# A change to a kernel

A Trainium2 kernel in raw Bass. Each change is traced through the code before it is run; then its result is given, and at the end why.

## The inputs

From the reference program:

~~~python
D_MODEL = 1024
BATCH = 1
SEQ = 512
DEPTH = 1
SSD_EXPAND = 2
D_SSD = SSD_EXPAND * D_MODEL
SSD_HEADDIM = 64
SSD_HEADS = D_SSD // SSD_HEADDIM
SSD_GROUPS = 8
SSD_STATE = 128
SSD_CONV = 4
SSD_CHUNK = 128
D_XBC = D_SSD + 2 * SSD_GROUPS * SSD_STATE
POOL_WINDOWS = (2, 4, 8, 16)
POOL_GROUPS = len(POOL_WINDOWS)
D_POOL = D_MODEL
POOL_GDIM = D_POOL // POOL_GROUPS
N_BRANCHES = 2
SPLIT_OFFSETS = (D_SSD, D_SSD + D_XBC, D_SSD + D_XBC + SSD_HEADS, D_SSD + D_XBC + SSD_HEADS + D_POOL)
D_IN_PROJ = D_SSD + D_XBC + SSD_HEADS + D_POOL + N_BRANCHES * D_MODEL
N_EXPERTS = 64
TOP_K = 8
N_EXPERT_GROUPS = 8
EXPERTS_PER_GROUP = N_EXPERTS // N_EXPERT_GROUPS
TOPK_GROUPS = 4
D_EXPERT = 256
D_SHARED = 256
ROUTED_SCALE = 2.5
MOE_BLOCK = 128
N_ADA = 6
EPS = 1e-6
DEPTH_2 = 2
N_A = DEPTH_2 // 2
N_B = DEPTH_2 - N_A
PLE_DIM = 256
RWKV_HEAD = 64
RWKV_HEADS = D_MODEL // RWKV_HEAD
DECAY_LORA = 64
ICLR_LORA = 64
GN_EPS = 64e-5
DIFF_HEAD = 64
ROPE_DIMS = DIFF_HEAD // 4
def setup_inputs(seed=0):
    out = dict(first_inputs(seed))
    for name, value in second_inputs(seed + 1).items():
        if name != "x":
            out[name + "_2"] = value
    return out
def setup_inputs(seed=0):
    import zlib
    import numpy as np
    out = dict(_drawn_inputs(seed))
    spreads = {}
    factors = {'D_skip': 3.647,
     'ssd_norm_g': 2.738,
     'pool_scale': 2.736,
     'norm_post_2': 3.162,
     'a_lnx_g_2': 3.975,
     'a_lnx_b_2': 2.958,
     'kv_norm_2': 3.965,
     'b_subln_2': 7.096,
     'ple_norm_2': 3.332}
    for name, (base, spread) in spreads.items():
        noise = np.random.default_rng([zlib.crc32(name.encode()), seed]).standard_normal(out[name].shape)
        drawn = base * np.exp(spread * noise) if base else spread * noise
        out[name] = jnp.asarray(drawn.astype(out[name].dtype))
    for name, factor in factors.items():
        out[name] = (out[name] * factor).astype(out[name].dtype)
    return out
~~~

## The kernel

This version passes the check below. Parts that the changes do not touch are left out, as marked.

~~~python
import numpy as np
import concourse.bass as bass
from concourse import mybir
F32 = mybir.dt.float32
I32 = mybir.dt.int32
ALU = mybir.AluOpType
ACT = mybir.ActivationFunctionType
AX = mybir.AxisListType
ds = bass.ds
P, T, D, KD, NT = 128, 512, 1024, 8, 4
HEAD = 64
E_ALL, F_E = 64, 256
# ... lines 13 to 17 left out
class Signal:
    def __init__(self, nc, book, name, by=1, first=0):
        self.sem, self.book, self.name, self.by, self.n = nc.alloc_semaphore(name), book, name, by, 0
        self.known = book.setdefault(name, {})
        self.named = {}
    def tick(self, *key):
        self.n += self.by
        if key:
            assert key not in self.named, (self.name, key)
            self.named[key] = self.n
        return self.sem, self.by
    def at(self, *key):
        if key not in self.named and key not in self.known:
            self.book.setdefault("unknown", set()).add((self.name, key))
        return self.sem, self.named.get(key, self.known.get(key, 1))
    def now(self):
        return self.sem, self.n
    def all(self):
        return self.sem, self.known.get("all", 1)
# ... lines 37 to 40 left out
class Steps:
    def __init__(self, K, name):
        make = lambda e: K.new_signal(f"{name}_{e}", 1)
        self.pe, self.act, self.dve, self.pool = make("products"), make("activations"), make("vectors"), make("pool")
FIRST = 4096
class Turns(Signal):
    first = FIRST
    def at(self, key, i):
        return self.sem, self.first + self.named.get((key,), self.known.get((key,), self.by)) + i * self.known.get("all", self.by)
    def now(self, i):
        return self.sem, self.first + self.n + i * self.known.get("all", self.by)
class TurnSteps:
    def __init__(self, K):
        self.pe, self.act, self.dve = K.new_turns("turn_products", 1), K.new_turns("turn_activations", 1), K.new_turns("turn_vectors", 1)
SPANS = ((0, 128), (0, 96), (96, 128), (0, 64), (64, 128), (0, 32), (32, 64))
def const_table():
    parts, cols = [], {}
    def put(name, a):
        a = np.asarray(a, np.float32)
        cols[name] = (sum(x.shape[1] for x in parts), a.shape[1])
# ... lines 61 to 63 left out
    wide = np.ones((P, 1))
    put("ident", r == c)
    put("ones", np.ones((P, P)))
    first = sum(x.shape[1] for x in parts)
# ... lines 68 to 108 left out
    return np.concatenate(parts, axis=1), cols, first, small
# ... lines 110 to 117 left out
class Weights:
    N = 6
    def __init__(self, K):
        self.K, self.next = K, 0
        self.slots = [K.sb(f"weights{n}", [P, 2048]) for n in range(self.N)]
        self.arrived = [K.new_signal(f"weights{n}_arrived") for n in range(self.N)]
        self.last = K.book.setdefault("weights_last", {})
    def take(self, n):
        self.next += n
        return self.next - n
    def tile(self, i, rows, cols):
        return self.slots[i % self.N][:, 0:rows * cols].rearrange("p (k n) -> p k n", n=cols)
    def tick(self, i):
        return self.arrived[i % self.N].tick(i)
    def here(self, i):
        return self.arrived[i % self.N].at(i)
    def left(self, i, signal):
        self.last[i] = signal.name
        return signal.tick("w", i)
    def gone(self, i):
        signal = next((s for s in self.K.signals if s.name == self.last.get(i - self.N)), self.arrived[0])
        return signal.at("w", i - self.N)
class Kernel:
    def __init__(self, nc, book):
        self.nc, self.book, self.signals = nc, book, []
        self.psum = nc.alloc_psum_tensor("psum_all", [P, 8, 512], F32)
        self.held = [None] * 8
        self.W = Weights(self)
        self.consts = self.sb("const_cols", [P, CONST_SMALL])
        self.vec = self.sb("vector_cols", [P, VEC_COLS])
        self.h = self.sb("h", [P, KD, T])
        self.u = self.sb("u", [P, KD, T])
        self.sq_both = self.sb("sq", [P, 2 * T])
        self.sq = [self.sq_both[:, n * T:n * T + T] for n in range(2)]
        self.rstd = self.sb("rstd", [P, T])
        self.mod = self.sb("mod", [P, 48])
        self.c_act = self.sb("c_act", [P, KD])
        self.ada = [self.sb(f"ada_sums{n}", [P, 256]) for n in range(2)]
        self.stat = self.sb("stat", [P, 64])
        self.eps, self.logs, self.log_at = self.stat[:, 24:28], self.stat[:, 40:60], 0
        self.join_w2, self.join_gain = self.stat[:, 8:16], self.stat[:, 28:36]
        self.BIG = 28000
        self.big = self.sb("big", [P, self.BIG])
        self.big_at = 0
    def sb(self, name, shape, dt=F32):
        return self.nc.alloc_sbuf_tensor(name, shape, dt)
    def new_signal(self, name, by=16):
# ... lines 165 to 167 left out
    def new_turns(self, name, by=16, first=FIRST):
        s = Turns(self.nc, self.book, name, by)
        s.first = first
        if first:
            self.nc.sync.sem_inc(s.sem, first)
        self.signals.append(s)
        return s
    def carve(self, *shape):
        n = int(np.prod(shape))
        a = self.big[:, self.big_at:self.big_at + n]
        self.big_at += n
        assert self.big_at <= self.BIG, self.big_at
        if len(shape) == 2:
            return a.rearrange("p (a b) -> p a b", b=shape[1])
        if len(shape) == 3:
            return a.rearrange("p (a b c) -> p a b c", b=shape[1], c=shape[2])
        return a
# ... lines 185 to 187 left out
    def col(self, name, k=0, n=1):
        a = VEC_AT[name] + k
        return self.vec[:, a:a + n]
    def bank(self, b, signal, *key):
        if self.held[b] is not None:
            s, k = self.held[b]
            self.nc.tensor.wait_ge(*s.at(*k))
        self.held[b] = signal, key
        return self.psum[:, b, :]
def load(K, i, view):
    if i >= K.W.N:
        K.nc.sync.wait_ge(*K.W.gone(i))
    K.nc.sync.dma_start(K.W.slots[i % K.W.N][:, 0:view.shape[-1]], view).then_inc(*K.W.tick(i))
def two_tiles(K, i, rows, n):
    return K.W.slots[i % K.W.N][:, 0:2 * rows * n].rearrange("p (a k n) -> p a k n", a=2, k=rows)
def products(pe, out, terms):
    for n, (lhsT, rhs) in enumerate(terms):
        last = pe.matmul(out, lhsT, rhs, start=n == 0, stop=n == len(terms) - 1)
    return last
def column_terms(w, j, src, rows=KD):
    return [(w[:, k, j * P:(j + 1) * P], src[:, k, :]) for k in range(rows)]
def transposes(K, pairs):
    for out, a in pairs:
        last = K.nc.tensor.transpose(out, a, K.c("ident")[0:a.shape[0], 0:a.shape[0]])
    return last
def tile(a, t):
    return a[:, t * P:(t + 1) * P]
# ... lines 215 to 221 left out
def pe_added_sum(K, q, name, last):
    pe = K.nc.tensor
    K.bank(7, q.act, name, "ln")
    pe.wait_ge(*q.dve.at(name, "added", last))
# ... lines 226 to 237 left out
def act_square_added(K, q, name, k, src):
# ... lines 239 to 241 left out
    act.activation(K.sq[k % 2][:, :], src, ACT.Square, scale=D ** -0.5).then_inc(*q.act.tick(name, "square", k))
def act_square(K, q, name, k, src):
# ... lines 244 to 246 left out
    act.activation(K.sq[k % 2][:, :], src, ACT.Square, scale=D ** -0.5).then_inc(*q.act.tick(name, "square", k))
def act_rstd(K, q, name):
# ... lines 249 to 253 left out
    act.activation(K.rstd[:, :], K.psum[:, 7, :], ACT.Ln, bias=K.eps[:, 0:1]).then_inc(*q.act.tick(name, "ln"))
    act.wait_ge(*q.act.now())
    act.activation(K.rstd[:, :], K.rstd[:, :], ACT.Exp, scale=-0.5).then_inc(*q.act.tick(name, "rstd"))
# ... lines 257 to 273 left out
    K.eps_here = q.dve.at("eps")
    act_rstd(K, q, "mix")
def dve_ada(K, q, s, i, after=None):
    dve, acc, w = K.nc.vector, K.ada[s % 2], K.W.tile(i, KD, 256)
    if after is not None:
        dve.wait_ge(*after)
    dve.wait_ge(*K.W.here(i))
    dve.tensor_scalar(acc[:, :], w[:, 0, :], K.c_act[:, 0:1], None, ALU.mult).then_inc(*q.dve.tick())
    for k in range(1, KD):
        dve.wait_ge(*q.dve.now())
        dve.scalar_tensor_tensor(acc[:, :], w[:, k, :], K.c_act[:, k:k + 1], acc[:, :], ALU.mult, ALU.add) \
            .then_inc(*(q.dve.tick() if k < KD - 1 else K.W.left(i, q.dve)))
def pe_ada(K, q, s, i, col):
    pe, acc = K.nc.tensor, K.ada[s % 2]
    pe.wait_ge(*q.dve.at("w", i))
    pe.matmul(K.psum[:, 6, col:col + 1], acc[:, 0:P], K.c("ones")[:, 0:1], start=True, stop=True)
    pe.matmul(K.psum[:, 6, col + 1:col + 2], acc[:, P:2 * P], K.c("ones")[:, 0:1], start=True, stop=True) \
        .then_inc(*q.pe.tick("ada", s))
# ... lines 292 to 296 left out
        at = 32 * (k % 4)
        ins = pe.matmul(K.psum[at:at + 32, b, 0:256], K.c_act[:, k:k + 1].to_broadcast([P, 32]), w[:, k, :],
                        start=k < 4, stop=k >= 4)
# ... lines 300 to 305 left out
    dve.tensor_scalar(K.ada[s % 2][:, :], K.psum[:, 4 + s % 2, 0:256], 1.0 / 32, None, ALU.mult).then_inc(*q.dve.tick("rows", s))
# ... lines 307 to 310 left out
        ins = pe.matmul(K.psum[:, 6, 2 * s + half:2 * s + half + 1], acc[:, half * P:half * P + P], K.c("ones")[:, 0:1],
                        start=True, stop=True)
# ... lines 313 to 338 left out
    dve.tensor_tensor(K.mod[:, 0:16], K.psum[:, 6, 0:16], K.col("b_ada", 0, 16), ALU.add) \
# ... lines 340 to 358 left out
class Ssd:
    def __init__(self, K):
        self.y = K.carve(16, T)
        self.headq, self.cdb = K.carve(4, NT, 32), K.carve(NT, 32)
        self.Dsk = K.carve(32)
        self.pre = [K.carve(T + 3) for _ in range(2)]
        self.post = [K.carve(4, T) for _ in range(2)]
        self.zs = [K.carve(NT, 256) for _ in range(2)]
        self.xs_tok, self.xdt, self.xdec = K.carve(NT, 256), K.carve(NT, 256), K.carve(NT, 256)
        self.B_tok, self.CB, self.prev = K.carve(NT, P), K.carve(NT, P), K.carve(NT, 256)
        self.ss, self.nss = K.carve(NT), K.carve(NT)
        at = K.big_at
        self.W, self.cs_all = K.carve(4, NT, P), K.carve(4, T)
        self.ytok, self.t1 = K.carve(NT, 256), K.carve(NT, 256)
        self.rows = K.big[0:32, at:at + 12 * T].rearrange("p (a b) -> p a b", b=T)
        self.scan = self.CB.rearrange("p a b -> p (a b)")
# ... lines 375 to 383 left out
        ins = pe.matmul(K.psum[0:32, 4, :], wt[:, k, :], K.u[:, k, :], start=k == 0, stop=k == KD - 1)
# ... lines 385 to 415 left out
    A = K.stat[0:32, 18:19]
# ... lines 417 to 577 left out
def ssd_act(K, X, q, qd, it, w0):
    act, b, f = K.nc.scalar, it, it + 1
    merge = lambda a: a.rearrange("p a b -> p (a b)")
    if b >= 0:
# ... lines 582 to 588 left out
        act.activation(merge(X.B_tok), K.psum[:, 6, :], ACT.Copy).then_inc(*q.act.tick("btok", b))
# ... lines 590 to 604 left out
    if b >= 0:
        act.wait_ge(*q.dve.at("ss", b))
        act.activation(X.nss, X.ss, ACT.Ln, scale=1.0 / 256, bias=K.eps[:, 0:1]).then_inc(*q.act.tick())
        act.wait_ge(*q.act.now())
        act.activation(X.nss, X.nss, ACT.Exp, scale=-0.5).then_inc(*q.act.tick("rstd", b))
    if f < 8:
        zs = X.zs[f % 2]
        act_silu(K, X, q, f, 3)
        for i in range(2):
            act.wait_ge(*(q.pe.at("Z", f, 0) if i == 0 else q.pe.at("w", w0 + 3 * f + 2)))
# ... lines 615 to 621 left out
def dve_conv(K, X, q, g, j):
# ... lines 623 to 626 left out
    dve.tensor_scalar(post, pre[:, 0:T], w(0), K.col("conv_b", c), ALU.mult, ALU.add).then_inc(*q.dve.tick())
# ... lines 628 to 631 left out
def ssd_dve(K, X, q, it):
# ... lines 633 to 672 left out
    if b >= 0:
        merge = lambda a: a.rearrange("p a b -> p (a b)")
        for i in range(2):
            two = slice(2 * i, 2 * i + 2)
            dve.wait_ge(*q.pe.at("Y", b, i))
# ... lines 678 to 688 left out
        dve.tensor_tensor(X.ytok, X.ytok, X.t1, ALU.add).then_inc(*q.dve.tick())
        dve.wait_ge(*q.dve.now())
        dve.wait_ge(*q.act.at("z", b, 1))
        dve.tensor_tensor(X.ytok, X.ytok, X.zs[b % 2], ALU.mult).then_inc(*q.dve.tick())
        dve.wait_ge(*q.dve.now())
        dve.tensor_tensor(X.t1, X.ytok, X.ytok, ALU.mult).then_inc(*q.dve.tick())
        dve.wait_ge(*q.dve.now())
        dve.tensor_reduce(X.ss, X.t1, AX.X, ALU.add).then_inc(*q.dve.tick("ss", b))
        dve.wait_ge(*q.act.at("rstd", b))
        dve.tensor_tensor(X.ytok, X.ytok, X.nss.unsqueeze(2).to_broadcast([P, NT, 256]), ALU.mult) \
# ... lines 699 to 713 stand in the diff
        load(K, w0 + 2 * gi + 1, A["t_pool"][gi])
PROJECT_BANK, MIX_BANK = (2, 0, 4, 2), (6, 0, 4, 6)
def pool_project_pe(K, q, gi, w0):
    pe, w = K.nc.tensor, K.W.tile(w0 + 2 * gi, KD, 256)
    pe.wait_ge(*K.W.here(w0 + 2 * gi))
    for j in range(2):
        b = PROJECT_BANK[gi] + j
        K.bank(b, q.act, "x", gi, j)
        products(pe, K.psum[:, b, :], column_terms(w, j, K.u)) \
            .then_inc(*(q.pe.tick("x", gi, 0) if j == 0 else K.W.left(w0 + 2 * gi, q.pe)))
def pool_pe(K, X, q, w0):
    pe = K.nc.tensor
    pool_project_pe(K, q, 2, w0)
    pool_project_pe(K, q, 3, w0)
    for gi in range(4):
        w = K.W.tile(w0 + 2 * gi + 1, 2, 256)
        pe.wait_ge(*K.W.here(w0 + 2 * gi + 1))
        for j in range(2):
# ... lines 732 to 738 stand in the diff
    for s in (before.pe, before.act, before.dve):
        act.wait_ge(*s.all())
    for n, win in enumerate(X.WINDOWS):
        at = CONST_COLS[f"inv{win}"][0]
        act.dma_start(X.inv[n], A["shape_consts"][:, at:at + T]).then_inc(*K.inv_in.tick(n))
    def copy_x(gi):
        for j in range(2):
            if gi >= 2:
                act.wait_ge(*q.dve.at("pooled", gi - 2, j))
            act.wait_ge(*(q.pe.at("x", gi, 0) if j == 0 else q.pe.at("w", w0 + 2 * gi)))
            act.activation(X.xp[gi % 2][j][:, X.PAD:], K.psum[:, PROJECT_BANK[gi] + j, :], ACT.Copy) \
                .then_inc(*q.act.tick("x", gi, j))
    def scale_mixed(gi):
        for j in range(2):
            act.wait_ge(*(q.pe.at("mixed", gi, 0) if j == 0 else q.pe.at("w", w0 + 2 * gi + 1)))
            act.activation(X.mixed[:, 2 * gi + j, :], K.psum[:, MIX_BANK[gi] + j, :], ACT.Copy,
                           scale=K.col("pool_scale", 2 * gi + j)).then_inc(*q.act.tick("mixed", gi, j))
    for gi in range(4):
        copy_x(gi)
    for gi in range(4):
        scale_mixed(gi)
def pool_dve(K, X, q, before, w0):
    dve, PAD = K.nc.vector, X.PAD
    for s in (before.pe, before.act, before.dve):
        dve.wait_ge(*s.all())
    for a in X.xp[0] + X.xp[1] + X.sums:
        dve.memset(a[:, 0:PAD], 0.0).then_inc(*q.dve.tick())
    for gi, win in enumerate(X.WINDOWS):
        for j in range(2):
            x = X.xp[gi % 2][j]
            cur, step, n = x, 1, 0
            dve.wait_ge(*q.act.at("x", gi, j))
            while step < win:
                nxt = X.sums[n % 2]
                dve.wait_ge(*q.dve.now())
                dve.tensor_tensor(nxt[:, PAD:], cur[:, PAD:], cur[:, PAD - step:PAD - step + T], ALU.add) \
                    .then_inc(*q.dve.tick())
                cur, step, n = nxt, 2 * step, n + 1
            other = X.sums[n % 2]
            dve.wait_ge(*q.dve.now())
            if j == 0:
# ... lines 780 to 840 stand in the diff
def residual_pe(K, X, q, before, w0):
    pe = K.nc.tensor
    pe.wait_ge(*before.dve.at("merged", KD - 1))
    for j in range(KD):
        w = w0 + j // 2
        if j % 2 == 0:
            pe.wait_ge(*K.W.here(w))
        K.bank(j % 4, q.dve, "h", j)
        products(pe, K.psum[:, j % 4, :], column_terms(K.W.tile(w, KD, 256), j % 2, X.merged)) \
            .then_inc(*(q.pe.tick("out", j) if j % 2 == 0 else K.W.left(w, q.pe)))
    pe_added_sum(K, q, "ffn", KD - 2)
    pe_last_sum(K, q, "ffn", KD - 1)
def residual_dve(K, q, before, w0):
    dve = K.nc.vector
    dve.wait_ge(*before.dve.at("mod"))
# ... lines 856 to 861 left out
    K.nc.vector.wait_ge(*q.act.at("ffn", "rstd"))
# ... lines 863 to 882 left out
BLOCKS = list(blocks())
# ... lines 884 to 895 left out
class Moe:
    TURN, AHEAD, RING, LEAD = 12, 8, 12, 6
    def __init__(self, K):
# ... lines 899 to 906 left out
        self.count, self.extra, self.upto, self.base, self.hot, self.hot2, self.one = (K.carve(E_ALL) for _ in range(7))
        self.minus, self.num, self.gx, self.wx = K.carve(1), K.carve(8), K.carve(NT), K.carve(NT)
        self.key, self.better, self.swap, self.order = K.carve(2), K.carve(E_ALL), K.carve(E_ALL), K.carve(E_ALL)
# ... lines 910 to 918 left out
        last = K.carve(D)
# ... lines 920 to 923 left out
    def part(self, r, n, rows, cols):
        return self.ring[LOAD_OF[r, n] % self.RING][:, 0:rows * cols].rearrange("p (k n) -> p k n", n=cols)
# ... lines 926 to 931 left out
def moe_sp(K, A, X, q, w0):
# ... lines 933 to 936 left out
    for t in range(NT):
        sp.wait_ge(*q.act.at("row", t, 1))
        sp.dma_start(K.u_rows[t * P:(t + 1) * P, :], X.x_rows[t]).then_inc(*K.u_stored.tick(t))
# ... lines 940 to 955 left out
def router_pe(K, X, q, qu, w):
    pe, wt = K.nc.tensor, K.W.tile(w, KD, E_ALL)
    pe.wait_ge(*K.W.here(w))
# ... lines 959 to 961 left out
        ins = pe.matmul(K.psum[half(k % 2), 5, :], wt[:, k, :], K.u[:, k, :], start=k < 2, stop=k >= KD - 2)
# ... lines 963 to 966 left out
        ins = pe.matmul(K.psum[:, 4, t * E_ALL:(t + 1) * E_ALL], tile(K.sq[0], t), K.c("eye64"), start=True, stop=True)
# ... lines 968 to 983 left out
def router_dve(K, X, q, before):
    dve, G = K.nc.vector, 8
    ts, tt = dve.tensor_scalar, dve.tensor_tensor
# ... lines 987 to 1003 left out
    other = X.gs.unsqueeze(2).to_broadcast([P, NT, G, G])
    this = X.gs.unsqueeze(3).to_broadcast([P, NT, G, G])
# ... lines 1006 to 1021 left out
    wide = lambda a: merge(a).unsqueeze(2).to_broadcast([P, NT * G, 8])
# ... lines 1023 to 1082 left out
        ins = pe.matmul(K.psum[:, 5, t * E_ALL:(t + 1) * E_ALL], tile(X.chosenT, t), X.swap[e], start=True, stop=True)
    ins.then_inc(*q.pe.tick("mine"))
    for t in range(NT):
        ins = pe.matmul(K.psum[:, 6, t * E_ALL:(t + 1) * E_ALL], tile(X.scoreT, t), X.swap[e], start=True, stop=True)
# ... lines 1087 to 1105 left out
def places_dve(K, X, q):
    dve = K.nc.vector
    ts, tt = dve.tensor_scalar, dve.tensor_tensor
# ... lines 1109 to 1115 left out
def extra_places_dve(K, X, q):
    dve = K.nc.vector
    ts, tt = dve.tensor_scalar, dve.tensor_tensor
# ... lines 1119 to 1141 left out
def select_dve(K, X, q, b):
    dve, n, parts = K.nc.vector, b % 2, BLOCKS[b]
# ... lines 1144 to 1146 left out
    for i, (r, first, start, end) in enumerate(parts):
# ... lines 1148 to 1157 left out
def list_dve(K, X, q, b):
    dve, info, rows, parts = K.nc.vector, X.info[b % X.TURN], K.rows[b % X.TURN], BLOCKS[b]
# ... lines 1160 to 1162 left out
    dve.tensor_copy(info[:, 0:2 + len(parts)], K.psum[:, 7, 0:2 + len(parts)]).then_inc(*q.dve.tick("rows", b))
    dve.wait_ge(*q.dve.now())
    dve.scalar_tensor_tensor(info[:, 6:7], info[:, 1:2], X.minus, info[:, 0:1], ALU.mult, ALU.add).then_inc(*q.dve.tick())
    for i, (_, _, start, end) in enumerate(parts[1:]):
# ... lines 1167 to 1170 left out
        for i, (_, _, start, end) in enumerate(parts):
# ... lines 1172 to 1204 left out
    for r, _, start, end in BLOCKS[b]:
# ... lines 1206 to 1208 left out
    pe, xT, bank = K.nc.tensor, X.xT[b % 2], b % 2
# ... lines 1210 to 1212 left out
        for r, _, _, _ in BLOCKS[b]:
# ... lines 1214 to 1247 left out
    for r, _, _, _ in BLOCKS[b]:
# ... lines 1249 to 1276 left out
def add_pool(K, X, q, e):
    pool, y, rows, parts = K.nc.gpsimd, X.y[e % len(X.y)], K.rows[e % X.TURN], BLOCKS[e]
# ... lines 1279 to 1288 left out
    pool.indirect_dma_start(K.total_rows, bass.IndirectOffsetOnAxis(ap=rows[:, n:n + 1], axis=0), y, None,
                            bounds_check=T - 1, oob_is_err=False, compute_op=ALU.add).then_inc(*K.added.tick(e))
    for i in range(1, len(parts)):
        pool.wait_ge(*(K.added_other.now() if K.added_other.n else K.cleared.at("all_in")))
        pool.indirect_dma_start(K.other_rows, bass.IndirectOffsetOnAxis(ap=rows[:, 2 + i:3 + i], axis=0), y, None,
                                bounds_check=T - 1, oob_is_err=False, compute_op=ALU.add) \
# ... lines 1295 to 1297 left out
def moe_pe(K, X, q, qu, w0):
    pe = K.nc.tensor
    wg, wu, wd = K.W.tile(w0 + 1, KD, F_E), K.W.tile(w0 + 2, KD, F_E), K.W.tile(w0 + 3, 2, D)
# ... lines 1301 to 1418 left out
def extra_dve_choose(K, X, q, i):
    dve = K.nc.vector
    ts, tt = dve.tensor_scalar, dve.tensor_tensor
# ... lines 1422 to 1445 left out
    dve, info, rows = K.nc.vector, X.info[0], K.rows[0]
# ... lines 1447 to 1464 left out
def extra_pe(K, X, q, i):
    pe, x, xT, s = K.nc.tensor, X.x_rows[0], X.xT[0], K.W.slots
    tiles = lambda n, rows, cols: s[n][:, 0:rows * cols].rearrange("p (k n) -> p k n", n=cols)
# ... lines 1468 to 1485 left out
        ins = products(pe, K.psum[:, 2 + half, :],
                       [(X.hidT[0][:, j, :], tiles(2, 2, D)[:, j, half * 512:half * 512 + 512]) for j in range(2)])
# ... lines 1488 to 1499 left out
    pool, rows = K.nc.gpsimd, K.rows[0]
    pool.wait_ge(*q.dve.at("rows", i))
    pool.sem_inc(K.waits_alone, 1)
    pool.indirect_dma_start(X.x_rows[0], None, K.u_rows, bass.IndirectOffsetOnAxis(ap=rows[:, 0:1], axis=0)) \
# ... lines 1504 to 1508 left out
    pool.indirect_dma_start(K.total_rows, bass.IndirectOffsetOnAxis(ap=rows[:, 1:2], axis=0), X.y[0], None,
                            compute_op=ALU.add).then_inc(*K.turn_added.tick("added"))
# ... lines 1511 to 1550 left out
    pe, rows = K.nc.tensor, slice(32 * (k % 4), 32 * (k % 4) + 32)
# ... lines 1552 to 1621 left out
class Inputs:
    def __init__(self, K):
        first = K.carve(KD, T)
        self.out = [K.carve(T) for _ in range(4)]
        self.dx = K.carve(KD, T)
        second, third = K.carve(KD, T), K.carve(KD, T)
        self.mix = {R_: second, K_: third, W_: first, A_: second, V_: third, G_: first}
        self.small = K.carve(T)
# ... lines 1630 to 1645 left out
        ins = pe.matmul(K.psum[:, j % 4, :], K.W.tile(w, KD, 256)[:, k, j % 2 * P:(j % 2 + 1) * P], X.mix[c][:, k, :],
                        start=k == 0, stop=k == KD - 1)
# ... lines 1648 to 1657 left out
    for first in (0, 4):
# ... lines 1659 to 1722 left out
    at = CONST_COLS["scan64"][0]
# ... lines 1724 to 1734 left out
def inputs_dve(K, X, q, before, w0):
# ... lines 1736 to 1743 left out
    def mixed(c, k):
# ... lines 1745 to 1772 left out
class Pairs:
    def __init__(self, K):
# ... lines 1775 to 1779 left out
        K.big_at = GATE_COLS + STORE_COLS
        self.ins, self.gate = [K.carve(5, T) for _ in range(2)], [K.carve(T) for _ in range(2)]
        self.scan, self.one_minus = K.carve(T), K.carve(KD)
        self.L, self.Em, self.Ep, self.En, self.kk, self.kk2, self.rl, self.k2 = (K.carve(T) for _ in range(8))
        self.be, self.ka, self.TaT = K.carve(T), K.carve(T), K.carve(T)
# ... lines 1785 to 1792 left out
        self.M, self.MT, self.N, self.NT, self.X, self.O16, self.O32, self.ak = spare[0:8]
# ... lines 1794 to 1845 left out
    K.nc.tensor.wait_ge(*q.dve.at("be", p))
# ... lines 1847 to 1983 left out
    pe, rows = K.nc.tensor, half(c % 2)
# ... lines 1985 to 1992 left out
        ins = pe.matmul(K.psum[rows, 4 + h, HEAD:P], al_rh(X, p, c)[half(h), 1, :], X.St[half(h), :], start=True, stop=True)
# ... lines 1994 to 1997 left out
    pe, n, rows, t = K.nc.tensor, p % 2, half(c % 2), c // 2
# ... lines 1999 to 2006 left out
        ins = pe.matmul(K.psum[half(h), 6, 0:HEAD], X.kat[n][rows, 2 * t + h, :], X.vt[n][rows, 2 * t + h, :], start=False, stop=True)
# ... lines 2008 to 2253 left out
    act.activation(X.Ep, X.L, ACT.Exp, scale=-SLOW).then_inc(*q.act.tick("Ep", p))
# ... lines 2255 to 2262 left out
    act.activation(X.En, X.L, ACT.Exp, scale=SLOW).then_inc(*q.act.tick("En", p))
# ... lines 2264 to 2268 left out
    act.activation(X.Em, X.Em, ACT.Exp, scale=-SLOW).then_inc(*q.act.tick("Em", p))
# ... lines 2270 to 2282 left out
    act.activation(X.rl, X.rl, ACT.Exp, scale=-0.5).then_inc(*q.act.tick("length", p))
# ... lines 2284 to 2348 left out
def mask_dve(K, X, q, p, name, key, dst, mask, part=None):
    dve, b = K.nc.vector, MIDDLE_BANK[name]
    dve.wait_ge(*q.pe.at(name, p))
    if part is None:
        src = K.psum[:, b:b + 2, 0:NT * HEAD].rearrange("p h (t n) -> p h t n", n=HEAD)
    else:
        src = K.psum[:, b:b + 2, :].rearrange("p h (t n) -> p h t n", n=P)[:, :, :, HEAD * part:HEAD * (part + 1)]
# ... lines 2356 to 2681 left out
class After:
    def __init__(self, K):
        self.out = K.carve(KD, T)
        self.pT = K.carve(2, T)
        self.sig = [K.carve(T) for _ in range(2)]
class EarlyOut:
    def __init__(self, K, q, w0, src, row_ready, banks):
        self.K, self.q, self.w0, self.src, self.row_ready, self.banks, self.made = K, q, w0, src, row_ready, banks, 0
    def pe(self, here, n):
        K, pe, cols = self.K, self.K.nc.tensor, len(self.banks)
# ... lines 2692 to 2706 left out
    def bank(self, j):
        return self.banks[j] if j < len(self.banks) else j % min(len(self.banks), 4)
# ... lines 2709 to 2716 left out
def after_pe(K, X, q, early, w0, more):
    pe = K.nc.tensor
    early.rest_pe()
    for j in range(len(early.banks), KD):
# ... lines 2721 to 2724 left out
        products(pe, K.psum[:, b, :], column_terms(K.W.tile(w, KD, 256), j % 2, early.src)) \
# ... lines 2726 to 2808 left out
class Attention:
    def __init__(self, K):
        self.o = K.carve(KD, T)
        self.hk = K.carve(KD, T)
        self.cos, self.sin = K.carve(T), K.carve(T)
        self.lq, self.lam = K.carve(4, HEAD), K.carve(8)
        self.q, self.k, self.v, self.gate = ([K.carve(T) for _ in range(2)] for _ in range(4))
        self.turned, self.of, self.sq = K.carve(T), K.carve(T), K.carve(T)
        self.probs = [K.carve(T) for _ in range(4)]
        self.pT = [K.carve(T) for _ in range(2)]
        self.st = K.carve(4, 2, 4)
# ... lines 2820 to 2970 left out
def attention_act(K, A, X, q, s, w0):
# ... lines 2972 to 2999 left out
    if front:
        act.wait_ge(*q.pe.at("w", w0 + 2 * f + 1))
        act.activation(X.v[f % 2], K.psum[:, 7, :], ACT.Copy).then_inc(*q.act.tick("v", f))
# ... lines 3003 to 3032 left out
def head_norm_dve(K, X, q, h):
    dve = K.nc.vector
    dve.wait_ge(*q.act.at("o rstd", h))
# ... lines 3036 to 3063 left out
def attention_start_act(K, A, X, q, before):
    act = K.nc.scalar
    for s in (before.pe, before.act, before.dve):
        act.wait_ge(*s.all())
# ... lines 3068 to 3074 left out
def attention_start_dve(K, X, q, before):
    dve = K.nc.vector
    for s in (before.pe, before.act, before.dve):
        dve.wait_ge(*s.all())
    for dst, name, at in ((K.u, "norm_pre_2", KD), (X.hk, "kv_norm_2", 0)):
        for k in range(KD):
            dve.scalar_tensor_tensor(dst[:, k, :], K.h[:, k, :], K.col(name, at + k), K.rstd[:, :], ALU.mult, ALU.mult) \
                .then_inc(*q.dve.tick("hk" if dst is X.hk else "u", k))
# ... lines 3083 to 3088 left out
    dve.tensor_tensor(lam[:, 2:3], lam[:, 1:2], lam[:, 0:1], ALU.subtract).then_inc(*q.dve.tick())
    dve.wait_ge(*q.dve.now())
    dve.tensor_scalar(lam[:, 2:3], lam[:, 2:3], LAM_INIT, None, ALU.subtract).then_inc(*q.dve.tick())
    dve.tensor_scalar(lam[:, 3:4], K.col("b_subln_2"), 1.0 - LAM_INIT, None, ALU.mult).then_inc(*q.dve.tick())
    dve.wait_ge(*q.dve.now())
    dve.wait_ge(*K.rope_in.at(1))
def first_mixer(K, A):
    q0, qd, q1, q2, q3, q4 = (Steps(K, n) for n in "start decay ssd pool comb mixed".split())
# ... lines 3097 to 3101 left out
    K.nc.scalar.wait_ge(*q0.dve.at("mod"))
# ... lines 3103 to 3111 left out
    for it in range(-1, 8):
        ssd_pe(K, X, q1, it, w, q2, w_pool)
        ssd_act(K, X, q1, qd, it, w)
        ssd_dve(K, X, q1, it)
        if it < 0:
            decay_pe_late(K, X, qd)
            decay_dve_late(K, X, qd)
            K.nc.vector.wait_ge(*qd.dve.now())
    K.big_at = 16 * T
    Y = X.y
    X = Pooling(K)
    pool_sp(K, A, w_pool)
# ... lines 3124 to 3137 stand in the diff
def experts(K, A, before):
    q, qx = Steps(K, "moe"), TurnSteps(K)
    K.big_at = 0
    X, w = Moe(K), K.W.take(4)
    moe_sp(K, A, X, q, w)
    moe_pe(K, X, q, before, w)
    moe_act(K, A, X, q, before, w)
    moe_dve(K, X, q, before, w)
# ... lines 3146 to 3148 left out
    w_inputs = K.W.take(INPUT_LOADS)
# ... lines 3150 to 3154 left out
def recurrence(K, A, before, w):
# ... lines 3156 to 3167 left out
    K.nc.vector.tensor_scalar(X.one_minus, K.col("a_k_a_2", 0, KD), -1.0, 1.0, ALU.mult, ALU.add).then_inc(*qp.dve.tick("one minus"))
# ... lines 3169 to 3176 left out
    for s in (qp.pe, qp.act, qp.dve):
        K.nc.sync.wait_ge(*s.all())
# ... lines 3179 to 3205 left out
def build_program(nc, A, out, book):
# ... lines 3207 to 3224 left out
    K.u_rows = nc.dram_tensor("u_rows", [T, D], F32, kind="Internal").ap()
# ... lines 3226 to 3245 left out
def kernel(**inputs):
    import concourse.bacc as bacc
    from concourse.bass_utils import run_bass_kernel_spmd
    a32 = {name: np.asarray(value, np.float32) for name, value in inputs.items()}
    def tiles(w, cols):
        k, n = w.shape
        return w.reshape(k // P, P, n // cols, cols).transpose(2, 1, 0, 3).reshape(n // cols, P, -1)
    def pairs(w1, w2):
        return np.concatenate([tiles(w1, P), tiles(w2, P)], axis=2)
    def experts(gate, up, down):
        one = lambda a, b, c: np.concatenate([tiles(a, F_E)[0], tiles(b, F_E)[0], tiles(c, D)[0]], axis=1)
        return np.concatenate([one(*e) for e in zip(gate, up, down)])
    w_in = a32["w_in"][0]
    columns = []
    for name, n in VECTORS:
        a = a32[name].reshape(-1)
        columns.append(np.pad(a, (0, n * P - a.size)).reshape(n, P).T)
    by_channel = lambda a: a.reshape(T, -1, P).transpose(2, 1, 0)
    arrays = {
        "vectors": np.concatenate(columns, axis=1), "shape_consts": CONSTS, "x_t": by_channel(a32["x"][0]),
        "p_t": np.stack([by_channel(a32["p_2"][n, 0]) for n in range(2)]),
        "t_ada": tiles(a32["w_ada"][0], 256), "t_z": tiles(w_in[:, 0:2048], 256), "t_x": tiles(w_in[:, 2048:4096], 256),
# ... lines 3268 to 3274 stand in the diff
        "t_rkvg": np.concatenate([tiles(w, 256) for w in a32["a_w_in_2"][0]]),
        "t_small": np.concatenate([tiles(a32[n][0], HEAD) for n in ("a_w1_2", "a_a1_2")]),
        "t_a_out": tiles(a32["a_w_out_2"][0], 256), "t_b_out": tiles(a32["b_w_out_2"][0], 256),
        "t_ple": np.concatenate([tiles(w, D) for w in a32["ple_w_2"]]),
        "t_ple_gate": np.concatenate([tiles(w, 256) for w in a32["ple_gate_2"]]),
        "t_qg": pairs(a32["b_w_in_2"][0][:, 0:D], a32["b_w_in_2"][0][:, D:2 * D]),
        "t_kv": pairs(a32["kv_w_2"][:, 0:D], a32["kv_w_2"][:, D:2 * D]),
    }
    for name in ("D_skip", "router_bias", "a_w2_2", "a_a2_2", "b_lambda_2"):
        arrays[f"in_{name}"] = a32[name]
# ... lines 3285 to 3294 left out
~~~

## The check

Each version is built for the chip and then run in the instruction-level simulator with its race detector on. The run must end, and the outputs must be finite and agree with the reference within bounds. A version can fail by a data race, a semaphore race, a deadlock, NaN or inf, wrong values, a read of memory that it has not written, or a refusal by the build. The simulator fills memory that was never written with NaN and refuses most reads of bytes that still belong to an earlier tile.

## Change 1, to the kernel above

~~~diff
--- before.py
+++ after.py
@@ -699,15 +699,102 @@
             .then_inc(*q.dve.tick("y", b))
     if f < 8:
         dve_conv(K, X, q, f, 3)
+HALF = T // 2
+class Rows:
+    def __init__(self, src, extra):
+        n = src.shape[1] // 2
+        self.a11, self.a21, self.a12, self.a22 = src[:, 0:n, 0:HALF], src[:, 0:n, HALF:T], src[:, n:2 * n, 0:HALF], src[:, n:2 * n, HALF:T]
+        self.s1, self.s2, self.s4 = extra
+        self.s3 = self.a21
+class Columns:
+    def __init__(self, b1, b2, extra):
+        n = b1.shape[1] // 2
+        self.b11, self.b21, self.b12, self.b22 = b1[:, 0:n, :], b1[:, n:2 * n, :], b2[:, 0:n, :], b2[:, n:2 * n, :]
+        self.t1, self.t2, self.t4 = (e.rearrange("p (k m) -> p k m", m=P) for e in extra)
+        self.t3 = self.b12
+def in_three(a, cols=None):
+    n = a.shape[1] // 3
+    parts = [a[:, i * n:(i + 1) * n] for i in range(3)]
+    return parts if cols is None else [x.rearrange("p (k t) -> p k t", t=cols) for x in parts]
+class Seven:
+    def __init__(self, K, banks):
+        self.banks = a, b, c = banks
+        self.r1 = K.psum[:, a, 0:HALF]
+        self.r4, self.r6 = K.psum[:, b, 0:HALF], K.psum[:, b, HALF:T]
+        self.r7, self.r5 = K.psum[:, c, 0:HALF], K.psum[:, c, HALF:T]
+def rows_dve(K, q, key, R, src_read=None):
+    dve, tt = K.nc.vector, K.nc.vector.tensor_tensor
+    tt(R.s1, R.a21, R.a22, ALU.add).then_inc(*q.dve.tick())
+    dve.wait_ge(*q.dve.now())
+    tt(R.s2, R.s1, R.a11, ALU.subtract).then_inc(*q.dve.tick())
+    dve.wait_ge(*q.dve.now())
+    tt(R.s4, R.a12, R.s2, ALU.subtract).then_inc(*q.dve.tick())
+    if src_read is not None:
+        dve.wait_ge(*src_read)
+    tt(R.s3, R.a11, R.a21, ALU.subtract).then_inc(*q.dve.tick("rows", key))
+def columns_dve(K, q, n, B):
+    tt = K.nc.vector.tensor_tensor
+    tt(B.t1, B.b12, B.b11, ALU.subtract).then_inc(*q.dve.tick())
+    K.nc.vector.wait_ge(*q.dve.now())
+    tt(B.t2, B.b22, B.t1, ALU.subtract).then_inc(*q.dve.tick())
+    tt(B.t3, B.b22, B.b12, ALU.subtract).then_inc(*q.dve.tick())
+    K.nc.vector.wait_ge(*q.dve.now())
+    tt(B.t4, B.b21, B.t2, ALU.subtract).then_inc(*q.dve.tick("columns", n))
+def part(pe, out, w, x, first=True):
+    n = w.shape[1]
+    for k in range(n):
+        ins = pe.matmul(out, w[:, k, :], x[:, k, :], start=first and k == 0, stop=k == n - 1, skip_group_check=not first)
+    return ins
+def seven_pe(K, q, n, R, rows_event, B, Z, r1_read):
+    pe = K.nc.tensor
+    K.bank(Z.banks[0], *r1_read)
+    part(pe, Z.r1, B.b11, R.a11).then_inc(*q.pe.tick("P1", n))
+    pe.wait_ge(*q.dve.at("columns", n))
+    K.bank(Z.banks[1], q.dve, "c21", n)
+    part(pe, Z.r4, B.t4, R.a22).then_inc(*q.pe.tick("P4", n))
+    pe.wait_ge(*rows_event)
+    K.bank(Z.banks[2], q.dve, "c12", n)
+    part(pe, Z.r7, B.t3, R.s3)
+    part(pe, Z.r5, B.t1, R.s1).then_inc(*q.pe.tick("P5", n))
+    part(pe, Z.r6, B.t2, R.s2).then_inc(*q.pe.tick("P6", n))
+    pe.wait_ge(*q.act.at("p1", n))
+    part(pe, Z.r1, B.b21, R.a12, False).then_inc(*q.pe.tick("P2", n))
+    pe.wait_ge(*q.act.at("p5", n))
+    return part(pe, Z.r5, B.b22, R.s4, False)
+def seven_act(K, X, q, n, Z, p1_read, p5_read):
+    act = K.nc.scalar
+    act.wait_ge(*q.pe.at("P1", n))
+    if p1_read is not None:
+        act.wait_ge(*p1_read)
+    act.activation(X.p1, Z.r1, ACT.Copy).then_inc(*q.act.tick("p1", n))
+    act.wait_ge(*q.pe.at("P5", n))
+    if p5_read is not None:
+        act.wait_ge(*p5_read)
+    act.activation(X.p5, Z.r5, ACT.Copy).then_inc(*q.act.tick("p5", n))
+def seven_dve(K, X, q, n, Z, done, c21, c22, c12):
+    dve, tt = K.nc.vector, K.nc.vector.tensor_tensor
+    dve.wait_ge(*q.act.at("p1", n))
+    dve.wait_ge(*q.pe.at("P6", n))
+    tt(c12, Z.r6, X.p1, ALU.add).then_inc(*q.dve.tick("g", n))
+    dve.wait_ge(*q.dve.now())
+    dve.wait_ge(*done)
+    tt(c22, Z.r7, c12, ALU.add).then_inc(*q.dve.tick())
+    dve.wait_ge(*q.dve.now())
+    tt(c21, Z.r4, c22, ALU.add).then_inc(*q.dve.tick("c21", n))
+    dve.wait_ge(*q.act.at("p5", n))
+    dve.wait_ge(*q.dve.now())
+    tt(c22, c22, X.p5, ALU.add).then_inc(*q.dve.tick("c22", n))
+    tt(c12, Z.r5, c12, ALU.add).then_inc(*q.dve.tick("c12", n))
 class Pooling:
     WINDOWS, PAD = (2, 4, 8, 16), 16
     def __init__(self, K):
+        self.mixed, self.work = K.carve(KD, T), K.carve(12 * T)
+        at = self.spare_at = K.big_at
         self.inv = [K.carve(T) for _ in range(4)]
         self.xp = [[K.carve(self.PAD + T) for _ in range(2)] for _ in range(2)]
         self.sums = [K.carve(self.PAD + T) for _ in range(2)]
-        self.pooled = [K.carve(2, T) for _ in range(2)]
-        self.mixed, self.merged = K.carve(KD, T), K.carve(KD, T)
-        self.gate = [[K.carve(T) for _ in range(2)] for _ in range(2)]
+        self.pooled = [K.carve(2, T) for _ in range(4)]
+        K.big_at = at
 def pool_sp(K, A, w0):
     for gi in range(4):
         load(K, w0 + 2 * gi, A["t_xp"][gi])
@@ -732,7 +819,7 @@
             b = MIX_BANK[gi] + j
             K.bank(b, q.act, "mixed", gi, j)
             pe.wait_ge(*q.dve.at("pooled", gi, 1))
-            products(pe, K.psum[:, b, :], column_terms(w, j, X.pooled[gi % 2], 2)) \
+            products(pe, K.psum[:, b, :], column_terms(w, j, X.pooled[gi], 2)) \
                 .then_inc(*(q.pe.tick("mixed", gi, 0) if j == 0 else K.W.left(w0 + 2 * gi + 1, q.pe)))
 def pool_act(K, A, X, q, before, w0):
     act = K.nc.scalar
@@ -780,61 +867,175 @@
                 dve.wait_ge(*K.inv_in.at(3))
             dve.tensor_tensor(other[:, PAD:], cur[:, PAD:], X.inv[gi], ALU.mult).then_inc(*q.dve.tick())
             dve.wait_ge(*q.dve.now())
-            if gi >= 2 and j == 0:
-                dve.wait_ge(*q.pe.at("w", w0 + 2 * gi - 3))
-            dve.tensor_tensor(X.pooled[gi % 2][:, j, :], other[:, PAD:], x[:, PAD:], ALU.subtract) \
+            dve.tensor_tensor(X.pooled[gi][:, j, :], other[:, PAD:], x[:, PAD:], ALU.subtract) \
                 .then_inc(*q.dve.tick("pooled", gi, j))
-def combine_sp(K, A, w0):
-    for j in range(KD):
-        w = w0 + 5 * j
-        load(K, w, A["t_gates"][j])
-        load(K, w + 1, A["t_br_ssd"][j])
-        load(K, w + 2, A["t_br_pool"][j])
-        for n in range(2):
-            load(K, w + 3 + n, A["t_ada"][8 + 2 * j + n])
-def combine_pe(K, Y, X, q, before, w0):
+class Combine:
+    OUTER, LOADS = 4, 36
+    def __init__(self, K, Y, X, w0):
+        self.K, self.w0 = K, w0
+        K.big_at = X.spare_at
+        even, odd = K.carve(4 * T), K.carve(6 * T)
+        self.merged = K.carve(KD, T)
+        self.gate = [[X.work[:, (8 + 2 * j + i) * T:(9 + 2 * j + i) * T] for i in range(2)] for j in range(2)]
+        self.wide = [[even[:, 0:2 * T], even[:, 2 * T:4 * T], K.sq_both[:, :]], in_three(odd)]
+        self.narrow = [in_three(a[:, 0:3 * T]) for a in (even, odd)]
+        self.y_rows = Rows(Y, in_three(X.work, HALF))
+        self.u_rows = Rows(K.u, (Y[:, 0:4, 0:HALF], Y[:, 4:8, 0:HALF], Y[:, 8:12, HALF:T]))
+        self.mixed_rows = Rows(X.mixed, in_three(X.work[:, 0:6 * T], HALF))
+        self.p1, self.p5 = K.rstd[:, 0:HALF], K.rstd[:, HALF:T]
+        self.pool_c21, self.pool_c22, self.pool_c12 = (K.sq_both[:, i * HALF:(i + 1) * HALF] for i in range(3))
+        self.sets = [Seven(K, (0, 1, 2)), Seven(K, (3, 4, 5))]
+    def loads_of(self, n):
+        if n < self.OUTER:
+            return [self.w0 + 4 * n, self.w0 + 4 * n + 1]
+        m = n - self.OUTER
+        return [self.w0 + 16 + 5 * (m // 3) + (0, 1, 4)[m % 3]]
+    def ada_of(self, s):
+        return self.w0 + 4 * (s // 2) + 2 + s % 2 if s < 8 else self.w0 + 16 + 5 * ((s - 8) // 2) + 2 + s % 2
+    def unit(self, n):
+        K, loads = self.K, self.loads_of(n)
+        if n < self.OUTER:
+            return Columns(K.W.tile(loads[0], 16, P), K.W.tile(loads[1], 16, P), self.wide[n % 2])
+        if (n - self.OUTER) % 3 == 2:
+            w = K.W.tile(loads[0], KD, 256)
+            return Columns(w[:, :, 0:P], w[:, :, P:2 * P], self.narrow[n % 2])
+        w = two_tiles(K, loads[0], KD, P)
+        return Columns(w[:, 0], w[:, 1], self.narrow[n % 2])
+    def done(self, q, n):
+        return q.pe.at("w", self.loads_of(n)[-1])
+def combine_sp(K, A, C):
+    for a in range(C.OUTER):
+        for i in range(2):
+            load(K, C.loads_of(a)[i], A["t_br_ssd"][2 * a + i])
+        for s in (2 * a, 2 * a + 1):
+            load(K, C.ada_of(s), A["t_ada"][8 + s])
+    for jj in range(4):
+        n = C.OUTER + 3 * jj
+        for i in range(2):
+            load(K, C.loads_of(n + i)[0], A["t_gates"][2 * jj + i])
+        for s in (8 + 2 * jj, 9 + 2 * jj):
+            load(K, C.ada_of(s), A["t_ada"][8 + s])
+        load(K, C.loads_of(n + 2)[0], A["t_br_pool"][jj])
+def combine_ssd_pe(K, C, q, a):
+    pe, (first, second) = K.nc.tensor, C.loads_of(a)
+    pe.wait_ge(*K.W.here(first))
+    pe.wait_ge(*K.W.here(second))
+    seven_pe(K, q, a, C.y_rows, q.dve.at("rows", "y"), C.unit(a), C.sets[a % 2], (q.act, "c11", a)).then_inc(*K.W.left(first, q.pe))
+    pe.sem_inc(*K.W.left(second, q.pe))
+def combine_unit_pe(K, C, q, n):
+    pe, (i,) = K.nc.tensor, C.loads_of(n)
+    pe.wait_ge(*K.W.here(i))
+    if (n - C.OUTER) % 3 == 2:
+        rows, key, r1_read = C.mixed_rows, "mixed", (q.dve, "pool", n)
+    else:
+        rows, key, r1_read = C.u_rows, "u", (q.act, "c11", n)
+    seven_pe(K, q, n, rows, q.dve.at("rows", key), C.unit(n), C.sets[n % 2], r1_read).then_inc(*K.W.left(i, q.pe))
+def combine_pe(K, C, q, before):
     pe = K.nc.tensor
     K.bank(6, q.dve, "mod")
-    for j in range(KD):
-        w = w0 + 5 * j
-        wg = two_tiles(K, w, KD, P)
-        for i in range(2):
-            pe.wait_ge(*K.W.here(w))
-            K.bank(i, q.act, "gate", j, i)
-            products(pe, K.psum[:, i, :], column_terms(wg[:, i], 0, K.u)) \
-                .then_inc(*(q.pe.tick("gate", j) if i == 0 else K.W.left(w, q.pe)))
-        if j == 0:
-            pe.wait_ge(*before.act.all())
-        pe.wait_ge(*K.W.here(w + 1))
-        K.bank(2, q.dve, "ssd", j)
-        products(pe, K.psum[:, 2, :], column_terms(K.W.tile(w + 1, 16, P), 0, Y, 16)).then_inc(*K.W.left(w + 1, q.pe))
-        pe.wait_ge(*K.W.here(w + 2))
-        K.bank(3, q.dve, "pool", j)
-        products(pe, K.psum[:, 3, :], column_terms(K.W.tile(w + 2, KD, P), 0, X.mixed)).then_inc(*K.W.left(w + 2, q.pe))
-        for n in range(2):
-            pe_ada(K, q, 8 + 2 * j + n, w + 3 + n, 2 * (2 * j + n))
-def combine_act(K, X, q, w0):
-    act = K.nc.scalar
-    for j in range(KD):
-        for i in range(2):
-            if j >= 2 and i == 0:
-                act.wait_ge(*q.dve.at("merged", j - 2))
-            act.wait_ge(*(q.pe.at("gate", j) if i == 0 else q.pe.at("w", w0 + 5 * j)))
-            act.activation(X.gate[j % 2][i], K.psum[:, i, :], ACT.Sigmoid).then_inc(*q.act.tick("gate", j, i))
-def combine_dve(K, X, q, w0):
-    dve = K.nc.vector
-    for j in range(KD):
-        w, gate = w0 + 5 * j, X.gate[j % 2]
-        for n in range(2):
-            dve_ada(K, q, 8 + 2 * j + n, w + 3 + n, q.pe.at("ada", 6 + 2 * j + n) if j else None)
+    def ada(s):
+        pe_ada(K, q, 8 + s, C.ada_of(s), 2 * s)
+    pe.wait_ge(*before.act.all())
+    for a in range(C.OUTER):
+        combine_ssd_pe(K, C, q, a)
+        ada(2 * a)
+        ada(2 * a + 1)
+    for jj in range(4):
+        n = C.OUTER + 3 * jj
+        combine_unit_pe(K, C, q, n)
+        combine_unit_pe(K, C, q, n + 1)
+        ada(8 + 2 * jj)
+        ada(9 + 2 * jj)
+        combine_unit_pe(K, C, q, n + 2)
+def combine_act(K, C, q):
+    act = K.nc.scalar
+    def differences(n):
+        seven_act(K, C, q, n, C.sets[n % 2], q.dve.at("g", n - 1) if n else None, q.dve.at("c22", n - 1) if n else None)
+        act.wait_ge(*q.pe.at("P2", n))
+    for a in range(C.OUTER):
+        differences(a)
+        act.activation(C.merged[:, 2 * a, 0:HALF], C.sets[a % 2].r1, ACT.Copy).then_inc(*q.act.tick("c11", a))
+    for n in range(C.OUTER, C.OUTER + 12):
+        jj, m = (n - C.OUTER) // 3, (n - C.OUTER) % 3
+        if m == 2:
+            seven_act(K, C, q, n, C.sets[n % 2], q.dve.at("g", n - 1), q.dve.at("c22", n - 1))
+            continue
+        differences(n)
+        j = 2 * jj + m
+        gate = C.gate[j % 2]
+        if j >= 2:
+            act.wait_ge(*q.dve.at("merged", j - 2))
+        act.activation(gate[0][:, 0:HALF], C.sets[n % 2].r1, ACT.Sigmoid).then_inc(*q.act.tick("c11", n))
+        act.wait_ge(*q.dve.at("c21", n))
+        act.activation(gate[0][:, HALF:T], gate[0][:, HALF:T], ACT.Sigmoid).then_inc(*q.act.tick("gate", j, 0))
+        act.wait_ge(*q.dve.at("c22", n))
+        act.wait_ge(*q.dve.at("c12", n))
+        act.activation(gate[1], gate[1], ACT.Sigmoid).then_inc(*q.act.tick("gate", j, 1))
+def combine_columns_dve(K, C, q, n):
+    dve = K.nc.vector
+    for i in C.loads_of(n):
+        dve.wait_ge(*K.W.here(i))
+    if n >= 2:
+        dve.wait_ge(*C.done(q, n - 2))
+    columns_dve(K, q, n, C.unit(n))
+def combine_early_dve(K, C, q, before):
+    dve = K.nc.vector
+    combine_columns_dve(K, C, q, 0)
+    dve.wait_ge(*before.act.all())
+    rows_dve(K, q, "y", C.y_rows)
+def combine_ssd_dve(K, C, q, j):
+    dve, gate = K.nc.vector, C.gate[j % 2][0]
+    dve.wait_ge(*q.act.at("gate", j, 0))
+    dve.tensor_tensor(gate, gate, C.merged[:, j, :], ALU.mult).then_inc(*q.dve.tick("ssd", j))
+def combine_gate_dve(K, C, q, n):
+    j = 2 * ((n - C.OUTER) // 3) + (n - C.OUTER) % 3
+    gate = C.gate[j % 2]
+    seven_dve(K, C, q, n, C.sets[n % 2], C.done(q, n), gate[0][:, HALF:T], gate[1][:, HALF:T], gate[1][:, 0:HALF])
+def combine_pool_dve(K, C, q, n):
+    dve, Z, jj = K.nc.vector, C.sets[n % 2], (n - C.OUTER) // 3
+    seven_dve(K, C, q, n, Z, C.done(q, n), C.pool_c21, C.pool_c22, C.pool_c12)
+    for j, lo, hi in ((2 * jj, Z.r1, C.pool_c21), (2 * jj + 1, C.pool_c12, C.pool_c22)):
+        gate = C.gate[j % 2]
         dve.wait_ge(*q.act.at("gate", j, 1))
-        for i, name in enumerate(("ssd", "pool")):
-            dve.wait_ge(*q.pe.at("w", w + 1 + i))
-            dve.tensor_tensor(gate[i], gate[i], K.psum[:, 2 + i, :], ALU.mult).then_inc(*q.dve.tick(name, j))
         dve.wait_ge(*q.dve.now())
-        dve.tensor_tensor(X.merged[:, j, :], gate[0], gate[1], ALU.add).then_inc(*q.dve.tick("merged", j))
-    dve.wait_ge(*q.pe.at("ada", 23))
-    dve.tensor_tensor(K.mod[:, 16:48], K.psum[:, 6, 0:32], K.col("b_ada", 16, 32), ALU.add).then_inc(*q.dve.tick("mod"))
+        for part_of, src in ((slice(0, HALF), lo), (slice(HALF, T), hi)):
+            dve.tensor_tensor(gate[1][:, part_of], gate[1][:, part_of], src, ALU.mult) \
+                .then_inc(*(q.dve.tick("pool", n) if (j % 2, part_of.start) == (1, HALF) else q.dve.tick()))
+    for j in (2 * jj, 2 * jj + 1):
+        dve.wait_ge(*q.dve.now())
+        dve.tensor_tensor(C.merged[:, j, :], C.gate[j % 2][0], C.gate[j % 2][1], ALU.add).then_inc(*q.dve.tick("merged", j))
+def combine_dve(K, C, q, before):
+    dve = K.nc.vector
+    def ada(s):
+        dve_ada(K, q, 8 + s, C.ada_of(s), q.pe.at("ada", 6 + s) if s else None)
+    combine_early_dve(K, C, q, before)
+    for a in range(C.OUTER):
+        combine_columns_dve(K, C, q, a + 1)
+        ada(2 * a)
+        ada(2 * a + 1)
+        if a == C.OUTER - 1:
+            dve.wait_ge(*q.pe.at("P4", a))
+            rows_dve(K, q, "u", C.u_rows)
+        seven_dve(K, C, q, a, C.sets[a % 2], C.done(q, a), C.merged[:, 2 * a, HALF:T], C.merged[:, 2 * a + 1, HALF:T],
+                  C.merged[:, 2 * a + 1, 0:HALF])
+    for jj in range(4):
+        n = C.OUTER + 3 * jj
+        combine_columns_dve(K, C, q, n + 1)
+        if jj == 0:
+            rows_dve(K, q, "mixed", C.mixed_rows)
+        ada(8 + 2 * jj)
+        ada(9 + 2 * jj)
+        combine_gate_dve(K, C, q, n)
+        combine_ssd_dve(K, C, q, 2 * jj)
+        combine_columns_dve(K, C, q, n + 2)
+        combine_gate_dve(K, C, q, n + 1)
+        if jj < 3:
+            combine_columns_dve(K, C, q, n + 3)
+        combine_ssd_dve(K, C, q, 2 * jj + 1)
+        if jj == 3:
+            dve.wait_ge(*q.pe.at("ada", 23))
+            dve.tensor_tensor(K.mod[:, 16:48], K.psum[:, 6, 0:32], K.col("b_ada", 16, 32), ALU.add).then_inc(*q.dve.tick("mod"))
+        combine_pool_dve(K, C, q, n + 2)
 def residual_sp(K, A, w0):
     for i in range(4):
         load(K, w0 + i, A["t_out"][i])
@@ -3124,14 +3325,14 @@
     pool_pe(K, X, q2, w_pool)
     pool_act(K, A, X, q2, q1, w_pool)
     pool_dve(K, X, q2, q1, w_pool)
-    w = K.W.take(40)
-    combine_sp(K, A, w)
-    combine_pe(K, Y, X, q3, q2, w)
-    combine_act(K, X, q3, w)
-    combine_dve(K, X, q3, w)
+    C = Combine(K, Y, X, K.W.take(Combine.LOADS))
+    combine_sp(K, A, C)
+    combine_pe(K, C, q3, q2)
+    combine_act(K, C, q3)
+    combine_dve(K, C, q3, q2)
     w = K.W.take(4)
     residual_sp(K, A, w)
-    residual_pe(K, X, q4, q3, w)
+    residual_pe(K, C, q4, q3, w)
     residual_dve(K, q4, q3, w)
     residual_act(K, q4)
     return q4
@@ -3268,7 +3469,7 @@
         "t_BC": pairs(w_in[:, 4096:5120], w_in[:, 5120:6144]), "t_dt": tiles(w_in[:, 6144:6176], 32),
         "t_xp": tiles(w_in[:, 6176:7200], 256), "t_gates": pairs(w_in[:, 7200:8224], w_in[:, 8224:9248]),
         "t_pool": np.concatenate([tiles(w, 256) for w in a32["pool_w"][0]]), "t_br_ssd": tiles(a32["w_br_ssd"][0], P),
-        "t_br_pool": tiles(a32["w_br_pool"][0], P), "t_out": tiles(a32["w_out"][0], 256),
+        "t_br_pool": tiles(a32["w_br_pool"][0], 256), "t_out": tiles(a32["w_out"][0], 256),
         "t_router": tiles(a32["w_router"][0], E_ALL),
         "t_shared": experts(a32["ws_gate"], a32["ws_up"], a32["ws_down"]),
         "t_experts": experts(a32["we_gate"][0], a32["we_up"][0], a32["we_down"][0]),
~~~

### Trace

1. Hunks in order.
- The first adds `Rows`, `Columns`, `Seven` and their PE, ACT and DVE parts: a seven-product form on half banks.
- `Pooling` gets `work` and four `pooled` buffers and loses `merged` and `gate`. `pool_pe` and `pool_dve` index `pooled[gi]`, and a slot wait goes.
- The combine part becomes 16 units over bank sets (0,1,2) and (3,4,5), weight slots mod 6, `p1`/`p5` in `rstd`, and sums in `sq_both`.
- The last hunks take 36 loads, pass `C` to `residual_pe`, and tile `t_br_pool` by 256.

2. Algebra. S1=A21+A22, S2=S1-A11, S3=A11-A21, S4=A12-S2; T1=B12-B11, T2=B22-T1, T3=B22-B12, and `t4` is B21-T2. Then C11=P1+P2, U2=P1+P6, U3=U2+P7, C21=U3+P4 with the turned sign, C22=U3+P5, C12=U2+P5+P3. `part(pe, Z.r5, B.b22, R.s4, False)` adds P3 onto P5, and `seven_dve` forms exactly these. The values are right.

3. Space. y ends at 8192, `mixed` at 12288, `work` at 18432. Pooling adds 2048+2112+1056+4096 = 9312, reaching 27744. Combine adds 2048+3072+4096, reaching 27648. Both are below 28000.

4. Do the overlays meet live data? `even` lies on `inv`, which only DVE reads, and `dve.wait_ge(*q.dve.now())` follows its last read. `odd` and `merged` lie on `xp`, `sums` and `pooled`. Their DVE writes follow `before.act.all()`, which covers the last mixing. ACT's own merged write follows its waits for the mixing products. The removed slot wait is covered by four separate pooled buffers. Closed.

5. Does `R.s3 = a21` in place lose an operand? No product reads a21; S1 has read it before the intervening DVE waits. The u extras lie in Y: `Y[:,0:4,0:HALF]` and `4:8` are a11, and `8:12,HALF:T` is a22. They are written after `q.pe.at("P4", 3)`, and P1 precedes P4 on PE, whose matmuls finish in program order by the Trainium skill's TensorE page. The y sums are last read in unit 3, and the mixed sums follow `combine_columns_dve(5)`, which waits for unit 3. The gates at blocks 8 to 11 of `work` are first written after P2 or P6 of unit 4.

6. PSUM. P7 and P5 share bank c, and P5's start clears bits after P7 is complete. P3 finds r5's bits set. P4 and P6 share bank b and neither is extended. P2 finds P1's bits. ACT reads r1 while PE works in banks b and c, and reads r5 while PE works in b or a. DVE reads r6 after P6 and r7 after `done`. Bank holders c11/pool, c21, c12 protect the turn n-2. For unit 15 the `pool` tick follows both r1 reads. Apart from semaphore accuracy, these are ordered.

7. Ring and cycle. Unit 0 loads w0, w0+1; adas use w0+2, w0+3; unit 1 uses w0+4, w0+5. Columns 2 need w0+8, w0+9, thus adas 0 and 1, which DVE issued in the preceding trip. Columns 4 need w0+16, thus w0+10, an ada of a=2. At jj=1, loads w0+21 and w0+22 need w0+15 and w0+16. At jj=3 the last load w0+35 needs w0+29, an ada of jj=2. ACT p1(n) needs g(n-1), which needs PE's earlier unit. No cycle appears.

8. `q.pe.at("ada", 6 + s) if s else None`: at s=1 the key is ("ada", 7). On q3's `products` signal the ticks begin at ("ada", 8). The removed line gave None for both parts of j=0. The new one enters `book["unknown"]` and returns `known.get(key, 1)`, value 1. As a runtime wait, it is met by P1(0) and is harmless. Whether an unknown key stops the build is decided in lines left out.

9. Two slots are released per outer unit: `.then_inc(*K.W.left(first, q.pe))` on the last P3 matmul, then `pe.sem_inc(*K.W.left(second, q.pe))`. Unit 0 counts P1=1, P4=2, P5=3, P6=4, P2=5, first=6, second=7. Can the separate increment arrive early? It carries no engine work. The Trainium skill's PSUM page says a sequencer-only semaphore operation waits only for dispatch of preceding instructions, not their completion, and that a trailing increment is not a completion signal. No drain or wait for the last product stands before it.

10. Take P2 still running, its count 5 outstanding. `pe.wait_ge(*q.act.at("p5", n))` precedes P3 but says nothing of P2: p5 depends on P5 only. P2 and P3 are eight matmuls each, within the 64-deep queue. The standalone increment may move the semaphore from 4 to 5. ACT's `act.wait_ge(*q.pe.at("P2", n))` is then met by that increment instead of P2's, and ACT reads r1 in bank 0 while PE adds into it.

11. Is the second slot's own wait hurt? Value 7 needs all seven increments, so `done(0)` stays sound. But value 6, for `gone(first)`, can be met with P3 outstanding. P3 reads b22 from the second slot, so that release alone hurts no data. The weak waits are those for intermediate values, P2 foremost. The same form returns in all four outer units; later units attach their one release to a matmul.

12. Remaining places. `t_br_pool` as four 256-wide tiles matches `range(4)` and `K.W.tile(.., KD, 256)`. Gate halves match c11, c21, c12, c22. `C.merged` has 8 by 512 as residual reads it. No GpSimd instruction or DMA touches PSUM.

13. Ranking. Arithmetic, space, ring order and bank turns hold. The leading forecast is a semaphore race: the unordered PE `sem_inc` shares a semaphore with matmul completions and can meet the P2 wait. It would give way only if the simulator orders that increment after the matmuls. The unknown key at s=1 is a secondary risk of a build refusal, undecided by the printed lines.

Verdict before the run: it fails with a semaphore race (chance of passing: 42 in 100).

### Result

The version failed with a semaphore race.

~~~text
SemaphoreRace: PE (I-3003) increments semaphore 187:comb_products from 6 to 7 and is not ordered after DVE (I-3904)'s wait for it >= 4, which can be met by PE (I-2984) (incremented it to 4) and also by this update: on hardware the wait may pass after either.
~~~

## Trying a fix

Step 9 found it. I-3003 is unit 0's unordered `pe.sem_inc`, nominally 6 to 7; DVE's >= 4 waits for P6 (I-2984), beside step 10's P2 wait. Each release needs a matmul: `b21` is the first slot's last read, `b22` the second's, so P2 and P3 fit.

~~~diff
--- before.py
+++ after.py
@@ -746,5 +746,5 @@
         ins = pe.matmul(out, w[:, k, :], x[:, k, :], start=first and k == 0, stop=k == n - 1, skip_group_check=not first)
     return ins
-def seven_pe(K, q, n, R, rows_event, B, Z, r1_read):
+def seven_pe(K, q, n, R, rows_event, B, Z, r1_read, first=None):
     pe = K.nc.tensor
     K.bank(Z.banks[0], *r1_read)
@@ -759,5 +759,5 @@
     part(pe, Z.r6, B.t2, R.s2).then_inc(*q.pe.tick("P6", n))
     pe.wait_ge(*q.act.at("p1", n))
-    part(pe, Z.r1, B.b21, R.a12, False).then_inc(*q.pe.tick("P2", n))
+    part(pe, Z.r1, B.b21, R.a12, False).then_inc(*(q.pe.tick("P2", n) if first is None else K.W.left(first, q.pe)))
     pe.wait_ge(*q.act.at("p5", n))
     return part(pe, Z.r5, B.b22, R.s4, False)
@@ -921,6 +921,6 @@
     pe.wait_ge(*K.W.here(first))
     pe.wait_ge(*K.W.here(second))
-    seven_pe(K, q, a, C.y_rows, q.dve.at("rows", "y"), C.unit(a), C.sets[a % 2], (q.act, "c11", a)).then_inc(*K.W.left(first, q.pe))
-    pe.sem_inc(*K.W.left(second, q.pe))
+    seven_pe(K, q, a, C.y_rows, q.dve.at("rows", "y"), C.unit(a), C.sets[a % 2], (q.act, "c11", a), first) \
+        .then_inc(*K.W.left(second, q.pe))
 def combine_unit_pe(K, C, q, n):
     pe, (i,) = K.nc.tensor, C.loads_of(n)
@@ -952,5 +952,5 @@
     def differences(n):
         seven_act(K, C, q, n, C.sets[n % 2], q.dve.at("g", n - 1) if n else None, q.dve.at("c22", n - 1) if n else None)
-        act.wait_ge(*q.pe.at("P2", n))
+        act.wait_ge(*(q.pe.at("w", C.loads_of(n)[0]) if n < C.OUTER else q.pe.at("P2", n)))
     for a in range(C.OUTER):
         differences(a)
~~~

Unit 0 now counts P1 to P6 as 1 to 4, P2 with the first release as 5 and P3 with the second as 6, all on matmuls in PE order. `done` still waits for P3. The first slot may reload during P3, but P3 reads only the second, and DVE's column reads precede P4. The main risk is a fault hidden behind this one; the unknown key ("ada", 7) stays a harmless wait for 1. Chance of passing: 77 in 100.

The patched version passed the check.

The run confirms that the message is gone and no second fault shows in the simulator; the patched version was not run on a chip. The patch cures the fault and gives up no part of the change. "Each release needs a matmul" is too strong: a PE wait for the first slot's count before the `sem_inc` would also order it. `if s else None` in `combine_dve` still asks for ("ada", 7), which nothing ticks on that semaphore, and could be mended.

## Why change 1 failed

For a wait for at least a count, an increment that it did not count is safe if it is ordered after the wait, or after the increments that the wait counted. The bare `sem_inc` is ordered after neither: the Trainium skill's PSUM page lets it fire once earlier matmuls are dispatched. Before the change each slot release that PE made in the combine part sat on its own group's last product. By that page a chip could be harmed too, with an unfinished P6 sum read and PE and DVE in one PSUM bank; not run.

The trace in hindsight. Steps 9 and 10 decided it: step 9 names the unattached increment, and step 10 works the race on ACT's P2 wait, where the message names DVE's P6 wait. The same reasoning reaches that wait when P6 is outstanding too.

The doubt in step 13, whether the simulator orders the increment after the matmuls, is settled: it does not. Step 8's unknown key ("ada", 7) rested on left-out lines; the patched version keeps it and passes, so it is no build refusal.

To carry over. When a change adds a bare `sem_inc` on PE to a semaphore that matmuls also increment, find which matmuls may still be outstanding at that point, and take the value the semaphore has without their increments. A wait for any count from that value plus one up to the count just before the `sem_inc` can pass with an increment that it counted still missing, unless the `sem_inc` is ordered after that wait.
